# A change to a kernel

A Trainium2 kernel in raw Bass. Each change is traced through the code before it is run; then its result is given, and at the end why.

## The inputs

From the reference program:

~~~python
D_MODEL = 1024
BATCH = 1
SEQ = 1024
DEPTH = 1
MEM_LEN = 256
EXPAND = 2
D_MIX = EXPAND * D_MODEL
GLA_HEADS = 4
GLA_HEAD_K = 128
GLA_HEAD_V = 256
GLA_KEY_WIDTH = GLA_HEADS * GLA_HEAD_K
GLA_VAL_WIDTH = GLA_HEADS * GLA_HEAD_V
GLA_LOWRANK = 16
GLA_GATE_TAU = 16.0
HGRN_HEADS = 4
HGRN_HEAD_DIM = 128
HGRN_WIDTH = HGRN_HEADS * HGRN_HEAD_DIM
LB_FLOOR = 1e-30
XATTN_HEADS = 4
XATTN_HEAD_DIM = 128
XATTN_WIDTH = XATTN_HEADS * XATTN_HEAD_DIM
SPLIT_SIZES = (GLA_KEY_WIDTH, GLA_KEY_WIDTH, GLA_VAL_WIDTH, GLA_LOWRANK,
               HGRN_WIDTH, HGRN_WIDTH, HGRN_WIDTH,
               XATTN_WIDTH,
               D_MIX)
D_IN_PROJ = 6160
CHUNK = 16
NORM_EPS = 1e-6
PLE_DIM = 256
CHUNK_2 = 128
A_GROUPS = 8
A_GROUP_DIM = D_MODEL // A_GROUPS
A_WIDTH = A_GROUPS * A_GROUP_DIM
B_HEADS = 8
B_QK_DIM = 64
B_V_DIM = 2 * B_QK_DIM
B_QK_WIDTH = B_HEADS * 2 * B_QK_DIM
B_WIDTH = B_HEADS * B_V_DIM
Q_BLOCK = 128
ROPE_THETA = 10000.0
LN_EPS = 1e-5
RMS_EPS = 1e-5
def setup_inputs(seed=0):
    out = dict(first_inputs(seed))
    for name, value in second_inputs(seed + 1).items():
        if name != "x":
            out[name + "_2"] = value
    return out
def setup_inputs(seed=0):
    import zlib
    import numpy as np
    out = dict(_drawn_inputs(seed))
    spreads = {}
    factors = {'gla_b_gate': 3.449,
     'a_ln_g_2': 35.718,
     'a_ln_b_2': 64.0,
     'a_b_s_2': 8.0,
     'b_lam_q1_2': 3.693,
     'b_lam_k1_2': 8.0,
     'b_lam_q2_2': 64.0,
     'b_lam_k2_2': 64.0,
     'b_subln_g_2': 8.0}
    for name, (base, spread) in spreads.items():
        noise = np.random.default_rng([zlib.crc32(name.encode()), seed]).standard_normal(out[name].shape)
        drawn = base * np.exp(spread * noise) if base else spread * noise
        out[name] = __import__('jax').numpy.asarray(drawn.astype(out[name].dtype))
    for name, factor in factors.items():
        out[name] = (out[name] * factor).astype(out[name].dtype)
    return out
~~~

## The kernel

This version passes the check below. Parts that the changes do not touch are left out, as marked.

~~~python
from contextlib import ExitStack
import concourse.bass as bass
import concourse.mybir as mybir
import numpy as np
F32 = mybir.dt.float32
F32R = mybir.dt.float32r
I32 = mybir.dt.int32
ACT = mybir.ActivationFunctionType
ALU = mybir.AluOpType
AX = mybir.AxisListType
P = 128
TOK = 1024
D = 1024
KT = D // P
NT = TOK // P
HALF = 512
# ... lines 17 to 24 left out
HEADS = 4
# ... lines 26 to 51 left out
def build(nc, I, out):
# ... lines 53 to 67 left out
    with ctx:
# ... lines 69 to 72 left out
        ident = sb("ident", [P, P])
# ... lines 74 to 78 left out
        norm_half = sb("norm_half", [P, 4])
# ... lines 80 to 109 left out
        with ExitStack() as own:
# ... lines 111 to 122 left out
            ron = sb("rec_on", [P, 2, 2 * P], F32, own)
            rjunk = sb("rec_junk", [P, 2 * P], F32, own)
            rmx = sb("rec_mx", [P, 2, HALF], F32, own)
# ... lines 126 to 191 left out
        def bank(n, count=1):
            return ctx.enter_context(nc.psum_tensor(f"bank{n}", [P, count, HALF], F32))
        ps_gemm = [bank(0)[:, 0, :], bank(1)[:, 0, :]]
        ps_a = bank(2, 2)
        ps_b = bank(4, 2)
        ps_6, ps_7 = bank(6)[:, 0, :], bank(7)[:, 0, :]
        ps_fill = [ps_a[:, 0, :], ps_a[:, 1, :], ps_b[:, 0, :], ps_b[:, 1, :]]
# ... lines 199 to 462 left out
        def p0_sp(sp):
            sp.dma_start(mem_in[:], I["mem"].rearrange("(t p) d -> p t d", p=P)).then_inc(mem_ld, 16)
            for to, of in ((ident, "ident"), (cols, "cols"), (causal, "causal")):
# ... lines 466 to 520 left out
        def memory_out(dve, n):
            dve.wait_ge(mem_prod, n + 1)
            of = ps_6 if n % 2 == 0 else ps_7
# ... lines 524 to 546 left out
        def bounds_dve(dve):
            nc.vector.tensor_scalar(norm_half[:], cols[:, GLAN:GLAN + 4], 0.5, None, ALU.mult)
# ... lines 549 to 565 left out
        def memory_product(pe, n):
# ... lines 567 to 570 left out
            o = (ps_6 if n % 2 == 0 else ps_7)[:, 0:MEM]
# ... lines 572 to 577 left out
        def p0_pe(pe):
            pe.wait_ge(consts_in, 48)
            pe.wait_ge(scaled, MT)
            for k in range(KT):
                if k >= 4:
                    pe.wait_ge(mem_ev, k - 3)
                for t in range(MT):
                    last = nc.tensor.transpose(ps_fill[k % 4][:, t * P:(t + 1) * P],
                                               mem_in[:, t, k * P:(k + 1) * P], ident[:])
# ... lines 587 to 596 left out
        def fill_transposes(pe, x, n0, ready, before, halves_=range(2)):
            for n in range(halves_[0] * KT, (halves_[-1] + 1) * KT):
                fill_transpose(pe, x, n0, ready, before, n)
        def fill_transpose(pe, x, n0, ready, before, n):
# ... lines 601 to 605 left out
            for j in range(CH):
                last = nc.tensor.transpose(ps_fill[n % 4][:, j * P:(j + 1) * P],
                                           x[:, CH * h + j, k * P:(k + 1) * P], ident[:])
# ... lines 609 to 623 left out
        def p1_sp(sp):
# ... lines 625 to 635 left out
            load_values(sp, 0, gla, 0)
            load_values(sp, 0, gla, 1)
            all_stored(sp, gemm1)
            load_gate(sp, 0, gla, 0)
            load_gate(sp, 0, gla, 1)
        def p1_pe(pe):
            gemm_pe(pe, gemm1[:1], lambda k, h: h * KT + k)
            pe.wait_ge(gl_low, 1)
            for h in range(2):
                for k in range(KT):
                    ah, al = [x[:, k, h * HALF:(h + 1) * HALF] for x in (at_hi, at_lo)]
                    nc.tensor.matmul(ps_b[:, h, :], gl_hi[:, k, :], ah, start=(k == 0), stop=(k == KT - 1),
                                     skip_group_check=True)
                    last = nc.tensor.matmul(ps_b[0:96, h, :], gl_hi[:, k, 0:96], al, start=False, stop=(k == KT - 1),
# ... lines 650 to 656 left out
        def low_rank_gates(pe, h):
# ... lines 658 to 661 left out
            for n in range(2):
                last = nc.tensor.matmul((ps_a, ps_b)[h % 2][:, n, :], up_hi[:, h * P:(h + 1) * P],
                                        glrT[:, n * HALF:(n + 1) * HALF], start=True, stop=True)
            last.then_inc(z_prod, 1)
        def p1_act(act):
            gemm_act(act, gemm1[:1])
            for h in range(2):
                act.wait_ge(gl_prod, h + 1)
                nc.scalar.activation(glrT[:, h * HALF:(h + 1) * HALF], ps_b[:, h, :], ACT.Copy).then_inc(gl_out, 1)
# ... lines 671 to 681 left out
            for n in range(s.n):
                for i in range(4):
# ... lines 684 to 686 left out
                    if n == 1:
                        decays(act, 0, gla, i // 2, i % 2)
# ... lines 689 to 705 left out
        def gate_inputs(act, pair):
            for h in (2 * pair, 2 * pair + 1):
# ... lines 708 to 710 left out
                nc.scalar.activation(lz[:, h % 2, :], (ps_a, ps_b)[h % 2][:].rearrange("p a n -> p (a n)"),
                                     ACT.Identity, bias=cols[:, GLAB + h:GLAB + h + 1]).then_inc(z_in, 1)
        def gate_logs(act, pair, part):
            d = 4 * pair
            for h in range(2):
# ... lines 716 to 718 left out
                elif part == 1:
# ... lines 720 to 725 left out
        def forget_logs(act, head, part):
# ... lines 727 to 729 left out
                act.wait_ge(g_dve, d + 1)
                nc.scalar.activation(e, lt[0][:], ACT.Exp).then_inc(g_act, 1)
            elif part == 1:
                act.wait_ge(g_act, a + 1)
                nc.scalar.activation(e, e, ACT.Ln, bias=1.0).then_inc(g_act, 1)
            elif part == 2:
                act.wait_ge(g_dve, d + 5)
                nc.scalar.activation(k, k, ACT.Exp).then_inc(g_act, 1)
                nc.scalar.activation(e, e, ACT.Exp).then_inc(g_act, 1)
                act.wait_ge(g_act, a + 4)
                nc.scalar.activation(e, e, ACT.Ln, bias=1.0).then_inc(g_act, 1)
            else:
                act.wait_ge(g_dve, d + 8)
                act.dma_start(logg[(HEADS + head) * P:(HEADS + head + 1) * P, :], lg[0][:]).then_inc(g_st, 16)
                act.dma_start(hgk[(HEADS + head) * P:(HEADS + head + 1) * P, :], k).then_inc(k_st, 16)
        def p1_dve(dve):
            for h in range(2):
                dve.wait_ge(gl_out, h + 1)
                low = glrT[LOW_COPY, h * HALF:(h + 1) * HALF]
                nc.vector.tensor_tensor(low, ps_b[LOW_COPY, h, :], low.bitcast(F32), ALU.subtract).then_inc(gl_low, 1)
            for n in range(2):
                for h in range(2):
                    z = lz[:, h, :]
                    dve.wait_ge(z_in, 2 * n + h + 1)
                    if n:
                        dve.wait_ge(g_act, 4)
                    nc.vector.scalar_tensor_tensor(lt[h][:], z, -1.0, z, ALU.mult, ALU.min).then_inc(g_dve, 1)
                for h in range(2):
                    dve.wait_ge(g_act, 4 * n + h + 3)
                    if n:
                        dve.wait_ge(g_st, 32)
                    nc.vector.scalar_tensor_tensor(lg[h][:], lz[:, h, :], 0.0, le[h][:], ALU.min,
                                                   ALU.subtract).then_inc(g_dve, 1)
            first_dve(dve)
            dve.wait_ge(gl_ld, 48)
            with dve.Fori(0, HEADS) as it:
                a, d = 2 * HEADS, 2 * HEADS
                floor, diff, rest = [lbc[:, n, bass.ds(it, 1)] for n in (4, 5, 6)]
                z = lf[:, bass.ds(it, 1), :].rearrange("p o n -> p (o n)")
                t, e, g, k = lt[0][:], le[0][:], lg[0][:], lk[:]
                nc.vector.scalar_tensor_tensor(t, z, -1.0, z, ALU.mult, ALU.min).then_inc(g_dve, 1)
                dve.wait_ge(g_act, it * 5 + (a + 2))
                nc.vector.scalar_tensor_tensor(t, z, 0.0, e, ALU.min, ALU.subtract).then_inc(g_dve, 1)
                dve.wait_ge(g_dve, it * 8 + (d + 2))
                dve.wait_ge(k_st, it * 16 + 16)
                nc.vector.tensor_tensor(k, t, z, ALU.subtract).then_inc(g_dve, 1)
                dve.wait_ge(g_dve, it * 8 + (d + 3))
                nc.vector.tensor_scalar(z, t, diff, None, ALU.add).then_inc(g_dve, 1)
                dve.wait_ge(g_dve, it * 8 + (d + 4))
                nc.vector.scalar_tensor_tensor(e, z, -1.0, z, ALU.mult, ALU.min).then_inc(g_dve, 1)
                dve.wait_ge(g_dve, it * 8 + (d + 5))
                nc.vector.tensor_scalar(z, z, 0.0, None, ALU.max).then_inc(g_dve, 1)
                dve.wait_ge(g_dve, it * 8 + (d + 6))
                dve.wait_ge(g_st, it * 16 + 16 * HEADS)
                dve.wait_ge(g_act, it * 5 + (a + 5))
                nc.vector.scalar_tensor_tensor(g, z, floor, e, ALU.add, ALU.add).then_inc(g_dve, 1)
                nc.vector.tensor_scalar(k, k, rest, None, ALU.mult).then_inc(g_dve, 1)
            rec_mask(dve, 0, 0)
            rec_sum(dve, 0, 0)
            rec_place(dve, 0, 0)
        r_const, r_in_g = sem("r_const"), [sem("r_in_g0"), sem("r_in_g1")]
        r_in_b, r_in_qk, r_in_v = [[sem(f"{n}{h}") for h in range(2)] for n in ("r_in_b", "r_in_qk", "r_in_v")]
        r_b, r_D, r_E = (sem(n) for n in ("r_b", "r_D", "r_E"))
        r_Z, r_Zs, r_sc, r_kt = sem("r_Z"), sem("r_Zs"), sem("r_sc"), sem("r_kt")
        r_kTe = credited("r_kTe", "act", 1)
        r_kv = credited("r_kv", "pe", 1)
        r_S = credited("r_S", "dve", 7)
        r_M = credited("r_M", "dve", 2)
        r_C, r_Q = sem("r_C"), sem("r_Q")
        r_R = credited("r_R", "dve", 1)
        r_o = credited("r_o", "pe", 8)
        r_ss, r_rs = sem("r_ss"), sem("r_rs")
        r_on = credited("r_on", "act", 2)
        r_F = credited("r_F", "pe", 2)
        r_mx = credited("r_mx", "dve", 1)
        r_st = credited("r_st", "sp", 16)
        gate_th, gate_silu = sem("gate_th"), sem("gate_silu")
        class Mixer:
            def __init__(self, nv, scale, q, k, at):
                self.nv, self.scale, self.q, self.k, self.at = nv, scale, q, k, at
# ... lines 810 to 820 stand in the diff
        def rec_block(n):
            return gemm_rec[n // 2], 0, n % 2
        def rec_tile(n):
            return *rec_block(n // 4), n % 4
        def rec_tiles_of(head, c):
            n = (head * NT + c) * REC_PARTS
            return range(n // PARTS, (n + REC_PARTS) // PARTS)
        def beside_chunk(pe, head, c, parts):
            for n in parts:
                part = (head * NT + c) * REC_PARTS + n
                gemm_part(pe, *rec_tile(part // PARTS), part % PARTS)
        def half(h):
            return slice(h * HALF, (h + 1) * HALF)
        def load_gates(sp, head, h):
            sp.dma_start(rb[:, half(h)], logg[bass.ds(row_of(sp, head), P), half(h)]).then_inc(r_in_b[h], 16)
        def load_qk(sp, row, mixer, h):
            for to, of in ((rq, mixer.q), (rk, mixer.k)):
                sp.dma_start(to[:, half(h)], of[bass.ds(row, P), half(h)]).then_inc(r_in_qk[h], 16)
        def load_values(sp, head, mixer, h):
            w = mixer.nv * P
            col = head * w + mixer.at if isinstance(head, int) else sp.snap(head * w + mixer.at)
            sp.dma_start(rv[:, CH * h:CH * (h + 1), 0:w], tok1[half(h), bass.ds(col, w)].rearrange("(t p) n -> p t n", p=P)
                         ).then_inc(r_in_v[h], 16)
        def mixed(sp, head, mixer):
            w = mixer.nv * P
            return bass.ds(head * w + mixer.at if isinstance(head, int) else sp.snap(head * w + mixer.at), w)
        def load_gate(sp, head, mixer, h):
            rows = mixed(sp, head, mixer)
            sp.dma_start(rgt[:, h, 0:mixer.nv, :], feat1[GATE:GATE + 2 * D, half(h)][rows, :].rearrange("(v p) n -> p v n", p=P)
                         ).then_inc(r_in_g[h], 16)
        def block_stored(sp, block):
            for n in range(SLOTS):
                sp.wait_ge(stored[n], 16 * (REC_AT + block + 2))
        def gate_stored(sp, head):
            if 2 <= head < HEADS:
                block_stored(sp, head - 2)
            elif head >= HEADS:
                block_stored(sp, 3 + 4 * ((head - HEADS) // 2))
        def query_stored(sp, head):
            if head >= HEADS:
                block_stored(sp, 2 + 4 * ((head - HEADS) // 2))
        def value_stored(sp, head):
            if head >= HEADS:
                block_stored(sp, 4 + (head - HEADS) // 2)
        def store_mixed(sp, head, mixer, h):
            rows = mixed(sp, head, mixer)
            sp.dma_start(mixT[:, half(h)][rows, :].rearrange("(v p) n -> p v n", p=P), rmx[:, 0:mixer.nv, :]).then_inc(r_st, 16)
        def first_sp(sp):
            sp.wait_ge(g_st, 16 * HEADS)
            load_gates(sp, 0, 0)
            sp.dma_start(reset[:], I["reset"].partition_broadcast(P)).then_inc(r_const, 16)
            load_qk(sp, 0, gla, 0)
            load_gates(sp, 0, 1)
            load_qk(sp, 0, gla, 1)
            sp.dma_start(lmask[:].rearrange("p l n -> p (l n)"), I["lmask"]).then_inc(r_const, 16)
            sp.dma_start(upper[:], I["upper"]).then_inc(r_const, 16)
        def first_dve(dve):
            dve.wait_ge(r_const, 48)
            for n in range(4):
                exponents(dve, 0, gla, n // 2, n % 2)
            short_operands(dve, 0, gla, 0)
        def first_pool(pool):
            for u in range(2):
                operands(pool, 0, gla, u)
        def p2_sp(sp):
            sp.wait_ge(g_st, 16 * 2 * HEADS)
            sp.wait_ge(k_st, 16 * (HEADS + 1))
            every_head(sp, head_sp)
        def blocks_begun(head, h):
            n = (head * NT + CH * h) * REC_PARTS
            per = 4 * PARTS
            return range(-(-n // per), -(-(n + CH * REC_PARTS) // per))
        def block_of_head(sp, head, h):
            for n in blocks_begun(head, h):
                load_block(sp, REC_AT + n + 2)
        def head_sp(sp, head, mixer, after):
            block_of_head(sp, head, 0)
            if after:
# ... lines 899 to 904 stand in the diff
                sp.wait_ge(r_E, head * 16 + 16)
                load_gates(sp, head + 1, 1)
                sp.wait_ge(r_o, head * 8 + (4 + 8))
                value_stored(sp, head + 1)
                load_values(sp, head + 1, after, 0)
            sp.wait_ge(r_mx, head * 8 + (4 + 1))
            store_mixed(sp, head, mixer, 0)
            block_of_head(sp, head, 1)
            if after:
                gate_stored(sp, head + 1)
                load_gate(sp, head + 1, after, 0)
                sp.wait_ge(r_o, head * 8 + (7 + 8))
                load_qk(sp, row, after, 1)
                sp.wait_ge(r_o, head * 8 + (8 + 8))
                load_values(sp, head + 1, after, 1)
            if not after:
                sp.wait_ge(r_st, 16 * (2 * HEADS + 1))
                fill_load(sp, mix_slots, mixT[0:D, :], FILLED0, range(3))
                sp.wait_ge(gate_silu, 2 * 2 * HEADS)
                fill_load(sp, mix_slots, mixT[0:D, :], FILLED0, range(3, 4))
                sp.wait_ge(r_o, head * 8 + (6 + 8))
                sp.dma_start(cmk[:].rearrange("p h m -> p (h m)"), mk_dram).then_inc(c_mem, 16)
                block_stored(sp, REC_BLOCKS - 3)
                cross_queries(sp, 0)
                sp.wait_ge(r_R, head * 8 + (8 + 1))
                sp.dma_start(X[:, :, 0:HALF], I["x"].rearrange("(t p) d -> p t d", p=P)[:, :, 0:HALF]).then_inc(x_in, 16)
                sp.wait_ge(r_o, head * 8 + (8 + 8))
                sp.dma_start(cmv[:].rearrange("p t n -> p (t n)"), mv_dram).then_inc(c_values, 16)
# ... lines 933 to 938 stand in the diff
            store_mixed(sp, head, mixer, 1)
        def block_halves(ap, s):
            v = ap.rearrange("p (n a s) -> p n a s", a=2, s=s)
            return v[:, :, 0, :], v[:, :, 1, :]
        def unit_tokens(u):
            return slice(u * UNIT, (u + 1) * UNIT)
        def part_levels(part):
            return range(FIRST) if part == 0 else range(FIRST, LEVELS)
        def ahead(head, mixer, after, n):
            return (head, mixer, n // 2, n % 2) if n < 2 * UNITS else (head + 1, after, n // 2 - UNITS, n % 2)
        def exponents(dve, head, mixer, u, part):
            here = unit_tokens(u)
            if part == 0:
                dve.wait_ge(r_in_b[u // 2], head * 16 + 16)
                nc.vector.tensor_tensor_scan(rb[:, here], reset[:], rb[:, here], 0.0, ALU.mult, ALU.add).then_inc(r_b, 1)
                dve.wait_ge(r_b, head * 4 + (u + 1))
                dve.wait_ge(r_o, head * 8 + (2 * u + 2))
            for j in part_levels(part):
                s = P >> (j + 1)
                d1, d2 = block_halves(rZ[:, u, j, :], s)
                b1, b2 = block_halves(rb[:, here], s)
                mid = b1[:, :, s - 1:s].broadcast_to([P, UNIT // (2 * s), s])
                nc.vector.tensor_tensor(d1, mid, b1, ALU.subtract)
                last = nc.vector.tensor_tensor(d2, b2, mid, ALU.subtract)
            if part == 1:
                b3 = rb[:, here].rearrange("p (c n) -> p c n", n=P)
                last = nc.vector.tensor_tensor(rZ[:, u, KS, :].rearrange("p (c n) -> p c n", n=P),
                                               b3[:, :, P - 1:P].broadcast_to([P, 2, P]), b3, ALU.subtract)
            last.then_inc(r_D, 1)
            if part == 1:
                dve.wait_ge(r_in_qk[u // 2], head * 32 + 32)
                dve.wait_ge(r_E, head * 16 + (4 * u + 2))
                nc.vector.tensor_tensor(rZ[:, u, QS, :], rZ[:, u, QS, :], rq[:, here], ALU.mult).then_inc(r_Q, 1)
        def decays(act, head, mixer, u, part):
            here = unit_tokens(u)
            act.wait_ge(r_D, head * 8 + (2 * u + part + 1))
            z = rZ[:, u, 0:FIRST, :] if part == 0 else rZ[:, u, FIRST:KS + 1, :]
            nc.scalar.activation(z, z, ACT.Exp, scale=mixer.scale).then_inc(r_E, 1)
            if part == 0:
                nc.scalar.activation(rZ[:, u, QS, :], rb[:, here], ACT.Exp, scale=mixer.scale).then_inc(r_E, 1)
                ends = rb[:, here].rearrange("p (c n) -> p c n", n=P)[:, :, P - 1]
                act.wait_ge(r_S, head * 7 + min(2 * u + 2, 7))
                nc.scalar.activation(rdec[:, 2 * u:2 * u + 2], ends, ACT.Exp, scale=mixer.scale).then_inc(r_E, 1)
        def operands(pool, head, mixer, u):
            here = unit_tokens(u)
            pool.wait_ge(r_in_qk[u // 2], head * 32 + 32)
            pool.wait_ge(r_E, head * 16 + (4 * u + 1))
            level_operands(pool, u, here, 0).then_inc(r_Z, 1)
        def short_operands(dve, head, mixer, u):
            here = unit_tokens(u)
            dve.wait_ge(r_E, head * 16 + (4 * u + 4))
            level_operands(dve, u, here, 1)
            dve.tensor_tensor(rZ[:, u, KS, :], rZ[:, u, KS, :], rk[:, here], ALU.mult).then_inc(r_Zs, 1)
        def level_operands(eng, u, here, part):
            for j in part_levels(part):
                s = P >> (j + 1)
                z1, z2 = block_halves(rZ[:, u, j, :], s)
                k1, _ = block_halves(rk[:, here], s)
                _, q2 = block_halves(rq[:, here], s)
                eng.tensor_tensor(z1, z1, k1, ALU.mult)
                last = eng.tensor_tensor(z2, z2, q2, ALU.mult)
            return last
        def p2_pool(pool):
            every_head(pool, head_pool_rec)
        def head_pool_rec(pool, head, mixer, after):
            for c in range(NT):
                if c % 2 == 0 and (after or c + 4 < 2 * UNITS):
                    operands(pool, *ahead(head, mixer, after, c + 4)[:3])
                pool.wait_ge(r_ss, head * 8 + (c + 1))
                root(pool, small[:, 8 + c:9 + c], small[:, c:c + 1], E1, r_rs, head * 16 + (2 * c + 1))
        def low_after(dve, tile):
            if tile % 4 == 3:
                n = REC_AT + tile // 4 + 2
                split_low(dve, n // 2, n % 2)
        def p2_dve(dve):
            exponents(dve, 0, gla, 2, 0)
            dve.wait_ge(g_st, 16 * 2 * HEADS)
            every_head(dve, head_dve_rec)
        def head_dve_rec(dve, head, mixer, after):
            w = mixer.nv * P
            for c in range(NT):
                then = (head, c + 1) if c < NT - 1 else (head + 1, 0) if after else None
                if c % 2 == 0 and (after or c + 3 < 2 * UNITS):
                    short_operands(dve, *ahead(head, mixer, after, c + 3)[:3])
                if after or c + 5 < 2 * UNITS:
                    exponents(dve, *ahead(head, mixer, after, c + 5))
                if then:
                    rec_mask(dve, *then)
                if c % CH == 1:
# ... lines 1028 to 1033 stand in the diff
                    rec_sum(dve, *then)
                if c < NT - 1:
                    dve.wait_ge(r_kv, head * 7 + (c + 2))
                    dve.wait_ge(r_o, head * 8 + (c + 1 + 8))
                    if c == 0:
                        nc.vector.tensor_copy(rS[:, 0:w], ps_kv[:, 0:w]).then_inc(r_S, 1)
                    else:
                        nc.vector.scalar_tensor_tensor(rS[:, 0:w], rS[:, 0:w], rdec[:, c:c + 1], ps_kv[:, 0:w],
                                                       ALU.mult, ALU.add).then_inc(r_S, 1)
                if then:
                    rec_place(dve, *then)
                if head or c:
                    for n in rec_tiles_of(head - (c == 0), (c - 1) % NT):
                        low_after(dve, n)
                else:
# ... lines 1049 to 1056 stand in the diff
            nc.vector.tensor_tensor(rM, ps_a[:, c % 2, :].rearrange("p (l n) -> p l n", n=BLK), lmask[:],
                                    ALU.mult).then_inc(r_M, 1)
        def rec_sum(dve, head, c):
            dve.wait_ge(r_M, head * 8 + (c + 3))
            nc.vector.tensor_reduce(rC[:], rM[:, 0:LEVELS].rearrange("p l n -> p n l"), AX.X, ALU.add).then_inc(r_C, 1)
        def rec_place(dve, head, c):
            dve.wait_ge(r_C, head * 8 + (c + 1))
            dve.wait_ge(r_o, head * 8 + (c - 1 + 8))
            nc.vector.tensor_scalar(rsc[:, c % 2, 0:BLK], rC[:], upper[:, 0:1], None, ALU.mult)
            nc.vector.scalar_tensor_tensor(rsc[:, c % 2, BLK:P], rC[:], upper[:, 1:2], rM[:, LEVELS, :], ALU.mult,
                                           ALU.add).then_inc(r_R, 1)
        def gated(dve, head, mixer, c):
            if c % CH == 0:
                dve.wait_ge(gate_silu, head * 2 + c // CH + 1)
                dve.wait_ge(r_st, head * 32 + 16 * (c // CH + 1))
            dve.wait_ge(r_F, head * 8 + (c + 1 + 2))
# ... lines 1073 to 1079 stand in the diff
            act.wait_ge(r_in_g[h], head * 16 + 16)
            if head or h:
                act.wait_ge(gate_silu, head * 2 + h)
            nc.scalar.activation(rth[:, 0:mixer.nv, :], rgt[:, h, 0:mixer.nv, :], ACT.Tanh, scale=0.5).then_inc(gate_th, 1)
        def gate_product(dve, head, mixer, h):
            g = rgt[:, h, 0:mixer.nv, :]
            dve.wait_ge(gate_th, head * 2 + h + 1)
            nc.vector.scalar_tensor_tensor(g, rth[:, 0:mixer.nv, :], 1.0, g, ALU.add, ALU.mult).then_inc(gate_silu, 1)
        def p2_act(act):
            every_head(act, head_act_rec)
        def head_act_rec(act, head, mixer, after):
            w = mixer.nv * P
            for c in range(NT):
                if c + 1 < NT - 1:
                    rec_keys(act, head, c + 1)
                    if head == 0 and c == 0:
                        decays(act, 0, gla, 2, 0)
                elif c == NT - 1 and after:
                    rec_keys(act, head + 1, 0)
                if c:
                    normed(act, head, mixer, c - 1)
                act.wait_ge(r_o, head * 8 + (c + 1 + 8))
                nc.scalar.activation(rjunk[:, 0:w], r_banks[c % 2][:, 0:w], ACT.Square, scale=w ** -0.5,
                                     accum_out=small[:, c:c + 1]).then_inc(r_ss, 1)
                if after or c + 5 < 2 * UNITS:
                    decays(act, *ahead(head, mixer, after, c + 5))
                if c % CH == 0:
                    gate_tanh(act, head, mixer, c // CH)
                if c < NT - 1:
                    beside_results(act, head, c)
                if not after and c == NT - 2:
                    act.wait_ge(tile_done, 4 * (gemm_rec[-1].first + 2) + 7)
                    fill_high(act, mix_slots, 0, range(3))
            if not after:
                fill_high(act, mix_slots, 0, range(3, 4))
            normed(act, head, mixer, NT - 1)
            if after:
                beside_results(act, head, NT - 1)
            else:
                evacuate(act, *rec_tile(REC_BLOCKS * 4 - 1))
        def beside_results(act, head, c):
            for n in rec_tiles_of(head, c):
                evacuate(act, *rec_tile(n))
                if n % 4 == 3:
                    split_high(act, *rec_block(n // 4))
        def normed(act, head, mixer, c):
            w = mixer.nv * P
            act.wait_ge(r_rs, head * 16 + (2 * c + 2))
            act.wait_ge(r_F, head * 8 + (c + 1))
            nc.scalar.activation(ron[:, c % 2, 0:w], r_banks[c % 2][:, 0:w], ACT.Copy,
                                 scale=small[:, 8 + c:9 + c]).then_inc(r_on, 1)
        def rec_keys(act, head, c):
            act.wait_ge(r_kt, head * 7 + (c + 1))
            act.wait_ge(r_kv, head * 7 + (max(c - 1, 0) + 1))
            nc.scalar.activation(rkT[:, c % 2, :], ps_keys, ACT.Copy).then_inc(r_kTe, 1)
        def p2_pe(pe):
            rec_products(pe, 0, 0)
            every_head(pe, head_pe_rec)
        def head_pe_rec(pe, head, mixer, after):
            w = mixer.nv * P
            for c in range(NT):
                u, tok = c // 2, slice(c % 2 * P, (c % 2 + 1) * P)
                if c < NT - 1:
# ... lines 1143 to 1148 stand in the diff
                        pe.wait_ge(r_in_v[c // CH], head * 16 + 16)
                    pe.wait_ge(r_kTe, head * 7 + min(c + 3, NT))
                    pe.wait_ge(r_S, head * 7 + (c + 7))
                    nc.tensor.matmul(ps_kv[:, 0:w], rkT[:, c % 2, :], rv[:, c, 0:w], start=True, stop=True).then_inc(r_kv, 1)
                pe.wait_ge(r_on, head * 8 + (c + 1))
                o = r_banks[c % 2][:, 0:w]
                if c:
                    pe.wait_ge(r_S, head * 7 + (c + 7))
                    pe.wait_ge(r_Q, head * 4 + (u + 1))
                    nc.tensor.matmul(o, rZ[:, u, QS, tok], rS[:, 0:w], start=True, stop=False)
# ... lines 1159 to 1174 stand in the diff
            if c % 2 == 0:
# ... lines 1176 to 1181 stand in the diff
            for j in range(1, LEVELS):
                for b in range(2):
                    rows = slice(b * BLK, (b + 1) * BLK)
                    z = rZ[:, u, j, tok][:, rows]
                    nc.tensor.matmul(to[rows, j - 1, :], z, z, start=True, stop=True)
            for b in range(2):
                rows = slice(b * BLK, (b + 1) * BLK)
                here = slice(c * P + b * BLK, c * P + (b + 1) * BLK)
                last = nc.tensor.matmul(to[rows, LEVELS - 1, :], rk[:, here], rq[:, here], start=True, stop=True)
# ... lines 1191 to 1197 stand in the diff
        c_values, VALUES_BEFORE = r_in_v[0], 16 * 2 * HEADS
        c_nm, c_r, c_t, c_te, c_o, c_ss, c_f, c_F = (
            sem(n) for n in ("c_nm", "c_r", "c_t", "c_te", "c_o", "c_ss", "c_f", "c_F"))
        c_s, c_rs = sem("c_s"), sem("c_rs")
        c_e = credited("c_e", "act", 4)
        c_on = credited("c_on", "dve", 1)
        c_mx = credited("c_mx", "dve", 4)
        c_st = [credited(f"c_st{j}", "act", 16) for j in range(2)]
        x_in, bc_in, x2_st = sem("x_in"), sem("bc_in"), sem("x2_st")
        C_AT = GATE + 3 * 512
        XSCALE = P ** -0.5
        PAIRS = HEADS // 2
        def halves():
            return [(j, hf, 2 * j + hf) for j in range(2) for hf in range(2)]
        def p3_sp(sp):
            fill_load(sp, mix_slots, mixT[0:D, :], FILLED0, range(7, LOADS))
            cross_queries(sp, 1)
            cross_gates(sp, 1)
            beside_cross.weights(sp, 0)
            all_stored(sp, gemm_rec)
            for head in (2, 3):
                sp.wait_ge(c_mx, 2 * head + 2)
                cross_queries(sp, head)
                cross_gates(sp, head)
                if head == 2:
                    sp.dma_start(X[:, :, HALF:], I["x"].rearrange("(t p) d -> p t d", p=P)[:, :, HALF:]).then_inc(x_in, 16)
            beside_cross.weights(sp, 1)
            for j in range(2):
                sp.wait_ge(c_st[j], 16 * 2)
            for n in (0, 1, 2, 4, 5, 6):
                rest_load(sp, n)
        def cross_queries(sp, head):
            sp.dma_start(cq[:, head % 2, :], feat1[XQ + head * P:XQ + (head + 1) * P, :]).then_inc(c_in[head % 2], 16)
        def cross_gates(sp, head):
            sp.dma_start(cg[:, head % 2, :], feat1[C_AT + head * P:C_AT + (head + 1) * P, :]).then_inc(c_in_g[head % 2], 16)
        REST_SLOTS = {0: 0, 1: 1, 2: 2, 4: 3, 5: 0, 6: 1}
        def rest_load(sp, n):
            slot, h, rows = REST_SLOTS[n], n // 4, D + n % 4 * (2 * P)
            if n > 4:
                sp.wait_ge(fill_lo, FILLED1 + 2 * slot + 2)
            sp.dma_start(rest_slots[slot], mixT[rows:rows + 2 * P, half(h)].rearrange("(a p) n -> p a n", p=P)
                         ).then_inc(part_in[slot], 16)
        def rest_slice(n, a):
            return cmx[:, a, half(n // 4)] if n % 4 == 3 else rest_slots[REST_SLOTS[n]][:, a, :]
        def rest_high(act, loads):
            for n in loads:
                if n % 4 == 3:
                    act.wait_ge(c_mx, 4 + 2 * PAIRS + 3 + n // 4)
                else:
                    act.wait_ge(part_in[REST_SLOTS[n]], 16 * (5 if n > 4 else 4))
                for a in range(2):
                    nc.scalar.activation(at_hi[:, n % 4 * 2 + a, half(n // 4)], rest_slice(n, a), ACT.Copy).then_inc(fill_hi, 1)
        def rest_low(dve, loads):
            for n in loads:
                for a in range(2):
                    k, here = n % 4 * 2 + a, half(n // 4)
                    dve.wait_ge(fill_hi, FILLED1 + 2 * n + a + 1)
                    nc.vector.tensor_tensor(at_lo[:, k, here], rest_slice(n, a), at_hi[:, k, here].bitcast(F32),
                                            ALU.subtract).then_inc(fill_lo, 1)
        def cross_scores(pe, it, j, hf):
            n = 2 * j + hf
            if n == 0 and it == 0:
                pe.wait_ge(c_mem, 16)
            if hf == 0:
                pe.wait_ge(c_in[j], it * 16 + 16)
            pe.wait_ge(c_e, it * 16 + (4 * n + 4))
            for b in range(CH):
                t = CH * hf + b
                last = nc.tensor.matmul(ps_a[:, b // 2, (b % 2) * MEM:(b % 2 + 1) * MEM], cq[:, j, t * P:(t + 1) * P],
                                        cmk[:, it * 2 + j, :], start=True, stop=True)
            last.then_inc(c_s, 1)
        def p3_pe(pe):
            for it in range(PAIRS):
                for j, hf, n in halves():
                    beside_cross.products(pe, it, 4 * n, lambda k, h: FILLED0 + h * KT + k)
                    if n or it:
                        cross_scores(pe, it, j, hf)
                    beside_cross.products(pe, it, 4 * n + 1, lambda k, h: FILLED0 + h * KT + k)
                    pe.wait_ge(c_e, it * 16 + (4 * n + 8))
                    pe.wait_ge(c_on, it * 4 + (n + 1))
                    for b in range(CH):
                        for m in range(MT):
                            i = MT * b + m
                            last = nc.tensor.transpose(ps_b[:, i // 4, (i % 4) * P:(i % 4 + 1) * P],
                                                       cp[:, b, m * P:(m + 1) * P], ident[:])
# ... lines 1283 to 1296 left out
                    for b in range(CH):
                        last = nc.tensor.transpose(ps_7[:, b * P:(b + 1) * P], con[:, b, :], ident[:])
                    last.then_inc(c_F, 1)
        def p3_act(act):
            for it in range(PAIRS):
                for j, hf, n in halves():
# ... lines 1303 to 1308 left out
                    for b in range(CH):
                        nc.scalar.activation(cp[:, b, :], ps_a[:, b // 2, (b % 2) * MEM:(b % 2 + 1) * MEM], ACT.Exp,
# ... lines 1311 to 1318 left out
                    nc.scalar.activation(cpT[:].rearrange("p j m n -> p (j m n)"), ps_b[:].rearrange("p a n -> p (a n)"),
# ... lines 1320 to 1352 left out
        def p3_dve(dve):
            for it in range(PAIRS):
                for j, hf, n in halves():
# ... lines 1356 to 1360 left out
                    nc.vector.reduce_max(small[:, 0:4], ps_a[:].rearrange("p a (j m) -> p (a j) m", m=MEM),
# ... lines 1362 to 1395 left out
                    tok = slice(hf * HALF, (hf + 1) * HALF)
                    nc.vector.scalar_tensor_tensor(cmx[:, j, tok], ps_7, norm_half[:, 3:4], cg[:, j, tok], ALU.mult,
# ... lines 1398 to 1805 left out
        def rope_third(eng, x, swapped, ready, done, head, third):
# ... lines 1807 to 1810 left out
            elif third == 1:
# ... lines 1812 to 1877 left out
        def head_dve(dve, it, last_head):
            scores_max(dve, it, 0)
            for qb in range(NT):
# ... lines 1881 to 1895 left out
                elif not last_head:
# ... lines 1897 to 1915 left out
        def outputs_norm(dve, it, qb):
            dve.wait_ge(d_rs, it * 16 + (2 * qb + 2))
            dve.wait_ge(d_F, it * 8 + (qb + 1))
            nc.vector.tensor_scalar(don[:, qb % 2, :], ps_7[:, 0:P], small[:, 13:14], None, ALU.mult).then_inc(d_on, 1)
        def outputs_gate(dve, it, qb):
            dve.wait_ge(d_F, it * 8 + (qb + 3))
            tok = slice(qb * P, (qb + 1) * P)
            nc.vector.scalar_tensor_tensor(dy[:, tok], ps_6[:, 0:P], dlam[:, 6:7], dg[it % 2][:, tok], ALU.mult,
                                           ALU.mult).then_inc(d_y, 1)
        def scores_max(dve, it, qb):
            for m, ps in enumerate((ps_a, ps_b)):
# ... lines 1927 to 1976 left out
        def head_act(act, it):
# ... lines 1978 to 1980 left out
            for qb in range(NT):
# ... lines 1982 to 1994 left out
                elif it < B_HEADS - 1:
# ... lines 1996 to 2006 left out
                nc.scalar.activation(djunk[:], ps_7[:, 0:P], ACT.Square, scale=P ** -0.5,
# ... lines 2008 to 2016 left out
        def attention_exp(act, it, qb):
            act.wait_ge(d_a, it * 8 + (qb + 1))
            for m, ps in enumerate((ps_a, ps_b)):
# ... lines 2020 to 2033 left out
        def head_pe(pe, it):
# ... lines 2035 to 2037 left out
            for qb in range(NT):
# ... lines 2039 to 2043 left out
                for j in range((qb + 4) // 4):
# ... lines 2045 to 2048 left out
                    for b in range(w):
                        kb = 4 * j + b
                        last = nc.tensor.transpose(ps_6[:, b * P:(b + 1) * P], da[:, kb * P:(kb + 1) * P], ident[:])
# ... lines 2052 to 2060 left out
                for kb in range(qb + 1):
                    last = nc.tensor.matmul(ps_7[:, 0:P], daT[:, kb, :], dv[it % 2][:, kb, :], start=(kb == 0), stop=(kb == qb))
# ... lines 2063 to 2067 left out
        def outputs_transpose(pe, it, qb):
            pe.wait_ge(d_on, it * 8 + (qb + 2))
            pe.wait_ge(d_y, it * 8 + (qb + 1))
            nc.tensor.transpose(ps_6[:, 0:P], don[:, qb % 2, :], ident[:]).then_inc(d_F, 1)
        def attention_scores(pe, it, qb):
# ... lines 2073 to 2075 left out
            elif qb >= 2:
                pe.wait_ge(d_e, it * 16 + (2 * (qb - 1) + 2))
            for a in range(0, n, HALF):
                w = min(HALF, n - a)
                for i, (q, k) in enumerate(((dqh, dkh), (dqh, dkl), (dql, dkh))):
                    for m, ps in enumerate((ps_a, ps_b)):
# ... lines 2082 to 2177 left out
        def mixing_pool(pool, it, last):
            for p in range(2):
                if p == 0:
                    deviations(pool, it, 1)
                elif not last:
# ... lines 2183 to 2248 left out
        def branch_mixed(dve, it, j):
# ... lines 2250 to 2252 left out
            nc.vector.tensor_tensor(mix, (ps_a, ps_b)[j % 2][:].rearrange("p a (g n) -> p (a g) n", n=P), sbs[:], ALU.add).then_inc(s_vn, 1)
# ... lines 2254 to 2263 left out
        def p7_pe(pe):
            ready = lambda k, h: FILLED3 + h * KT + k
            with pe.Fori(0, LOOP) as it:
                for j in range(4):
# ... lines 2268 to 2272 left out
                    for g in range(8):
                        last = nc.tensor.matmul((ps_a, ps_b)[j % 2][:, g // 4, (g % 4) * P:(g % 4 + 1) * P],
# ... lines 2275 to 2289 left out
        def p9_sp(sp):
            for it in range(2):
                for n in range(8):
                    row, tok = it * (4 * P) + n // 2 * P, half(n % 2)
                    sp.wait_ge(m_out, it * 8 + (n + 1))
                    for to, of in ((mga, feat2[GA:GA + D, tok]), (mgb, feat2[GB:GB + D, tok]), (mpb, prodB[:, tok])):
# ... lines 2296 to 2331 left out
        def last_tile(pe, n):
# ... lines 2333 to 2336 left out
            for j in range(2):
                tok = slice((2 * i + j) * P, (2 * i + j + 1) * P)
                o = ps_gemm[n % 2][:, j * CB:(j + 1) * CB]
                for k in range(KT):
                    wh, wl, ah, al = w_hi[b][:, k, :], w_lo[b][:, k, :], at_hi[:, k, tok], at_lo[:, k, tok]
# ... lines 2342 to 2555 left out
def kernel(**inputs):
# ... lines 2557 to 2574 left out
    arrays = {
# ... lines 2576 to 2590 left out
        "ident": np.eye(P, dtype=np.float32),
# ... lines 2592 to 2599 left out
    feed, I = {}, {}
# ... lines 2601 to 2603 left out
        I[name] = nc.dram_tensor(f"in_{name}", v.shape, mybir.dt.from_np(v.dtype), kind="ExternalInput").ap()
# ... lines 2605 to 2608 left out
~~~

## The check

Each version is built for the chip and then run in the instruction-level simulator with its race detector on. The run must end, and the outputs must be finite and agree with the reference within bounds. A version can fail by a data race, a semaphore race, a deadlock, NaN or inf, wrong values, a read of memory that it has not written, or a refusal by the build. The simulator fills memory that was never written with NaN and refuses most reads of bytes that still belong to an earlier tile.

## Change 1, to the kernel above

~~~diff
--- before.py
+++ after.py
@@ -810,11 +810,13 @@
         gla = Mixer(2, 1.0 / TAU, feat1[Q1:, :], feat1[K1:, :], 0)
         hgrn = Mixer(1, 1.0, feat1[HQ - HEADS * P:, :], hgk, HEADS * P)
         r_banks = (ps_b[:, 1, :], ps_6)
-        ps_keys, ps_kv = ps_b[:, 0, 0:P], ps_b[:, 0, 2 * P:]
+        ps_keys, ps_kv = ps_7[:, 0:P], ps_b[:, 0, 0:2 * P]
         def every_head(eng, body):
             for head in range(2 * HEADS):
                 body(eng, head, gla if head < HEADS else hgrn,
                      None if head == 2 * HEADS - 1 else gla if head < HEADS - 1 else hgrn)
+        def mixer_of(head):
+            return gla if head < HEADS else hgrn
         REC_AT = gemm_rec[0].first
         REC_BLOCKS = sum(s.n for s in gemm_rec)
         REC_PARTS = REC_BLOCKS * 4 * PARTS // (2 * HEADS * NT)
@@ -899,6 +901,9 @@
                 row = row_of(sp, head + 1)
                 sp.wait_ge(r_E, head * 16 + 8)
                 load_gates(sp, head + 1, 0)
+            if head:
+                head_left(sp, head - 1, mixer_of(head - 1), mixer)
+            if after:
                 query_stored(sp, head + 1)
                 sp.wait_ge(r_o, head * 8 + (3 + 8))
                 load_qk(sp, row, after, 0)
@@ -933,6 +938,9 @@
                 block_stored(sp, REC_BLOCKS - 2)
                 cross_gates(sp, 0)
                 fill_load(sp, mix_slots, mixT[0:D, :], FILLED0, range(4, 7))
+            if not after:
+                head_left(sp, head, mixer, after)
+        def head_left(sp, head, mixer, after):
             sp.wait_ge(r_mx, head * 8 + (8 + 1))
             if after:
                 load_gate(sp, head + 1, after, 1)
@@ -1028,6 +1036,8 @@
                     gate_product(dve, head, mixer, c // CH)
                 if c >= 2:
                     gated(dve, head, mixer, c - 2)
+                elif head:
+                    gated(dve, head - 1, mixer_of(head - 1), NT - 2 + c)
                 if not then:
                     fill_low(dve, mix_slots, FILLED0, range(3))
                 if then:
@@ -1049,8 +1059,9 @@
                     split_low(dve, REC_AT // 2, 1)
             if not after:
                 fill_low(dve, mix_slots, FILLED0, range(3, 4))
-            gated(dve, head, mixer, NT - 2)
-            gated(dve, head, mixer, NT - 1)
+            if not after:
+                gated(dve, head, mixer, NT - 2)
+                gated(dve, head, mixer, NT - 1)
         def rec_mask(dve, head, c):
             dve.wait_ge(r_sc, head * 8 + (c + 1))
             dve.wait_ge(r_R, head * 8 + (c + 1))
@@ -1073,7 +1084,7 @@
             tok = slice(c % CH * P, (c % CH + 1) * P)
             for v in range(mixer.nv):
                 n = v if mixer is gla else HGN - GLAN
-                last = nc.vector.scalar_tensor_tensor(rmx[:, v, tok], ps_7[:, v * P:(v + 1) * P], norm_half[:, n:n + 1],
+                last = nc.vector.scalar_tensor_tensor(rmx[:, v, tok], turned(head, c)[:, v * P:(v + 1) * P], norm_half[:, n:n + 1],
                                                       rgt[:, c // CH, v, tok], ALU.mult, ALU.mult)
             last.then_inc(r_mx, 1)
         def gate_tanh(act, head, mixer, h):
@@ -1143,6 +1154,10 @@
                     rec_products(pe, head, c + 1)
                 elif after:
                     rec_products(pe, head + 1, 0)
+                if c >= 2:
+                    rec_turn(pe, head, mixer, c - 2)
+                elif head:
+                    rec_turn(pe, head - 1, mixer_of(head - 1), NT - 2 + c)
                 beside_chunk(pe, head, c, range(REC_PARTS - 1))
                 if c < NT - 1:
                     if c % CH == 0:
@@ -1159,16 +1174,22 @@
                 pe.wait_ge(r_R, head * 8 + (c + 2))
                 nc.tensor.matmul(o, rsc[:, c % 2, :], rv[:, c, 0:w], start=(c == 0), stop=True).then_inc(r_o, 1)
                 beside_chunk(pe, head, c, range(REC_PARTS - 1, REC_PARTS))
-                if c:
-                    rec_turn(pe, head, mixer, c - 1)
             if not after:
+                rec_turn(pe, head, mixer, NT - 2)
+                pe.wait_ge(r_mx, head * 8 + (NT - 1))
                 cross_scores(pe, 0, 0, 0)
-            rec_turn(pe, head, mixer, NT - 1)
+                rec_turn(pe, head, mixer, NT - 1)
+        LAST_TURNS = 2 * HEADS * NT - 2
+        def turned(head, c):
+            return ps_a[:, c % 2, :] if head * NT + c < LAST_TURNS else ps_7
         def rec_turn(pe, head, mixer, c):
             pe.wait_ge(r_on, head * 8 + (c + 3))
-            pe.wait_ge(r_mx, head * 8 + (c + 1))
+            if head * NT + c < LAST_TURNS:
+                pe.wait_ge(r_M, head * 8 + (c + 3))
+            else:
+                pe.wait_ge(r_mx, head * 8 + (c + 1))
             for v in range(mixer.nv):
-                last = nc.tensor.transpose(ps_7[:, v * P:(v + 1) * P], ron[:, c % 2, v * P:(v + 1) * P], ident[:])
+                last = nc.tensor.transpose(turned(head, c)[:, v * P:(v + 1) * P], ron[:, c % 2, v * P:(v + 1) * P], ident[:])
             last.then_inc(r_F, 1)
         def rec_products(pe, head, c):
             u, tok = c // 2, slice(c % 2 * P, (c % 2 + 1) * P)
@@ -1176,6 +1197,8 @@
                 pe.wait_ge(r_Z, head * 4 + (u + 1))
                 pe.wait_ge(r_Zs, head * 4 + (u + 1))
             pe.wait_ge(r_M, head * 8 + (c + 1))
+            if head * NT + c >= 4:
+                pe.wait_ge(r_mx, head * 8 + (c - 2))
             to = ps_a[:, c % 2, :].rearrange("p (l n) -> p l n", n=BLK)
             z = rZ[:, u, 0, tok]
             nc.tensor.matmul(to[:, LEVELS, :], z, z[:, BLK:P], start=True, stop=True)
@@ -1191,7 +1214,6 @@
             last.then_inc(r_sc, 1)
             if c < NT - 1:
                 pe.wait_ge(r_kTe, head * 7 + (c + 1))
-                pe.wait_ge(r_S, head * 7 + (max(c, 1) + 6))
                 nc.tensor.transpose(ps_keys, rZ[:, u, KS, tok], ident[:]).then_inc(r_kt, 1)
         c_in, c_mem = [sem("c_in0"), sem("c_in1")], sem("c_mem")
         c_in_g, GATES_IN_BEFORE = r_in_g, 16 * 2 * HEADS
~~~

### Trace

1. The diff, hunk by hunk.
- `ps_keys` moves to bank 7 (`ps_7[:, 0:P]`). `ps_kv` moves to columns 0:256 of bank 4. `mixer_of` is new.
- `head_sp`: the tail (wait on `r_mx`, gate load, store of half 1) becomes `head_left`, run inside the next head, and at the end for the last head.
- `head_dve_rec`: the last two `gated` calls of a head move into the next head at c = 0 and 1; the last head keeps them at its end.
- `gated` reads `turned(head, c)`: bank `ps_a[:, c % 2]`, or `ps_7` for the final two chunks.
- `head_pe_rec`: `rec_turn` of chunk c-2 now follows `rec_products` of chunk c+1; at the end the turns of chunks 6 and 7 surround `cross_scores`.
- `rec_turn`: it waits on `r_M` in place of `r_mx`, except for the final two.
- `rec_products`: a wait on `r_mx` is added when `head * NT + c >= 4`, and the `r_S` wait before the key transpose goes.

2. Semaphore arithmetic, with g = head*8 + c. `r_M` has 2 credits and `rec_mask` adds 1 per chunk, so mask g brings it to g+3; `rec_sum` agrees (`r_M >= head * 8 + (c + 3)`). `r_mx` has 1 credit, so gated g gives g+2. `r_F` and `r_on` have 2 credits, so g gives g+3. `r_R` has 1, so place g gives g+2.

3. Keys and kv. The key transpose of chunk c waits `r_kTe >= head*7 + c + 1`, which means that ACT has copied the previous keys out of bank 7. kv alone now uses bank 4, and its matmul still waits `r_S >= head*7 + c + 7`, so DVE has read the previous kv. The removed `r_S` wait kept the key transpose off bank 4 while DVE read it; the keys have left that bank, so its removal closes.

4. Can `rec_products` overwrite a turn not yet read? Chunk g writes bank g%2. The last turn there before it is g-4, issued one PE iteration earlier. `r_mx >= g-2` means gated g-4 is complete. For g < 4 no turn precedes. Closed. The old scores there (chunk g-2) are covered by `r_M >= g+1`.

5. Can `rec_turn` overwrite scores not yet masked? PE iteration c issues turn g-2 into bank g%2. That bank holds the scores of chunk g, written in iteration c-1. The reader is `rec_mask` of g, so the needed value is `r_M >= g+3`. The new wait, with its own index g-2, is `r_M >= g+1`: only mask g-2. `rec_products` of g+1 already waited for g+2, mask g-1. The `r_M` wait is two chunks short, so another edge must supply the order.

6. Middle trip, head 1, c = 3 (g = 11). `rec_products` of 12 waits `r_mx >= 10`, gated 8. DVE runs gated 8 in its iteration for c = 2, after `rec_mask(dve, *then)` of chunk 11. The Trainium skill's TensorE page describes VectorE's queue as strict FIFO, and its VectorE page says that the next op does not start until the pipe empties, so gated 8 complete means mask 11 has read. Turn 9 is then ordered. At a head boundary (head 1, c = 0), `r_mx >= 7` is gated 5, after mask 8; turn 6 is ordered too. The steady state rests on the `r_mx` wait, not on `r_M`.

7. First trip with a turn: head 0, c = 2. `rec_products(pe, 0, 3)` has g = 3, so `if head * NT + c >= 4` is false and no `r_mx` wait runs. It waits `r_M >= 4` (mask 1) and, for keys, `r_kTe >= 4` (ACT keys 2). Then `rec_turn(0, 0)` waits `r_on >= 3` (normed 0) and `r_M >= 3` (mask 0). It writes `ps_a[:, 0, 0:256]`, where `rec_products(pe, 0, 2)` put scores in iteration 1. Mask 2 reads that bank.

8. Does an indirect path reach mask 2? DVE runs it in iteration 1, after `exponents` part 6. The previous output matmul on PE waits `r_R >= 3`, place 1, which is in DVE iteration 0. `r_S >= 8` is the copy in iteration 0. `r_Zs >= 2` is `short_operands` for u = 1, also iteration 0.
ACT's normed 0 waits `r_rs` and `r_F >= 1`. Before it ACT has done decays 5 (`r_D >= 6`, DVE iteration 0) and keys 2. Decays 6 and its `r_D` follow normed 0, and even exponents 6 precede mask 2. Pool's root 0 follows operands for u = 2, which wait on `r_E >= 9` from decays 4. None needs mask 2. The body of `gemm_part` is left out; its weights come from `split_low`, and the printed `low_after` calls serve a block two further on.

9. Timing at that trip. After place 1 DVE still has `split_low`, then a scan and the subtractions of exponents 6, before mask 2. PE after output 1 needs part of a projection, the products of chunk 3, and then the turn. Nothing holds it, so TensorE can write bank 2 before or during DVE's read. The PSUM page of the Trainium skill says TensorE write against VectorE read on one bank and quadrant is not arbitrated and raises a collision.

10. Last trip: head 7, c = 7. There is no next chunk, so `rec_products` is not called and its `r_mx` wait is absent. `rec_turn(7, 5)` has index 61, below `LAST_TURNS` = 62, so it goes to `ps_a[:, 1, :]`, holding the scores of chunk 63. Its wait is `r_M >= 64`, mask 61. Earlier, products of 63 waited `r_mx >= 61`, gated 59, which follows mask 62 only; output 62 waited place 62, still DVE iteration 5. Mask 63 belongs to iteration 6. The same gap opens again.

11. Remaining places. For deadlock: gated g in DVE iteration c = g+2 needs turn g, issued by PE in that iteration after products g+3, whose `r_mx` need is gated g-1, one DVE iteration back. Normed g needs turn g-2, earlier on PE. No cycle.
The delayed store: gated 0 of a head waits `r_st >= head*32 + 16`, which needs the previous head's half 1 store. `head_left` issues it after gated 7 of that head, at DVE c = 1, before gated 0 at c = 2. This closes.
Final turns: turn 62 in `ps_7` waits `r_mx >= 63`, gated 61; keys 62 were copied before kv 62 by its `r_kTe` wait. Turn 63 waits `r_mx >= 64`, gated 62. `cross_scores` follows `r_mx >= 63`, so turn 61 in `ps_a` has been read. Closed.

12. Weighing. The earliest fault is turn 0 against mask 2 on bank 2; turn 61 against mask 63 repeats it. Both are missing order on every schedule, and wrong scores would only be a consequence. The forecast is a data race in PSUM, found at the first turn.

Verdict before the run: it fails with a data race (chance of passing: 7 in 100).

### Result

The version failed with a data race.

~~~text
PsumBankConflict: PSUM bank conflict (core 0): PE WRITE(bank2) and the earlier DVE READ(bank2) both use PSUM bank 2, partitions 0-31, and nothing orders them: the earlier instruction is DVE instruction #180 and engine PE is only synchronized with DVE instructions through #169.
Prior Instruction I-6289 : DVE TensorTensor wait:S[r_R]>=3 out=[dt.float32@fill_set+1024:[[2048, 128], [1, 512]]] in=[dt.float32@bank2_set:[[1024, 128], [1, 512]], dt.float32@lmask_set:[[512, 128], [1, 512]]] op=AluOpType.mult  update:S[r_M]++1
Current Instruction I-12727 :  PE Matmult wait:S[r_M]>=3 out=[dt.float32@bank2_set:[[1024, 128], [1, 128]]] in=[dt.float32@ident_set:[[128, 128], [1, 128]], dt.float32@rec_on_set:[[512, 128], [1, 128]]] start_tensor_calc=True stop_tensor_calc=True is_transpose=True tile_size=(128, 128) tile_position=(0, 0) 
~~~

## Trying a fix

Step 5 of the trace found this fault. DVE instruction #180, waiting `r_R` >= 3, is mask 2 reading bank 2; PE's transpose waiting `r_M` >= 3 is turn 0, and #169 is the last DVE instruction it is ordered after. Turn c needs mask c+2, a count of c+5.

~~~diff
--- before.py
+++ after.py
@@ -1186,5 +1186,5 @@
             pe.wait_ge(r_on, head * 8 + (c + 3))
             if head * NT + c < LAST_TURNS:
-                pe.wait_ge(r_M, head * 8 + (c + 3))
+                pe.wait_ge(r_M, head * 8 + (c + 5))
             else:
                 pe.wait_ge(r_mx, head * 8 + (c + 1))
~~~

Turn 0 now waits for 5, mask 2, and turn 61 for 66, exactly the 2 credits plus 64 masks. Mask g comes in DVE iteration g-1 and needs scores g and place g-1, both fed by earlier PE work, so no cycle appears. A second fault could still show in the moved keys or the delayed `head_left`, where left-out waits in the block loads matter; the traced counts there hold, so passing is likely. Chance of passing: 86 in 100.

The patched version passed the check.

The pass confirms that no order is missing at either end of the run: turn 0 now follows mask 2, and turn 61 follows mask 63. The patched version was not run on a chip. The patch cures the fault and keeps the whole change. It gives up only the overlap of a turn with the mask that still reads the same bank. `turned` places no other write in `ps_a`, so no second place needs mending.

## Why change 1 failed

The deciding rule is the Trainium skill's PSUM page: TensorE writing and VectorE reading one bank and quadrant at once is not arbitrated. It raises an error and the read mostly gets wrong data, so a run on the chip would go wrong whenever the two overlap. If turn 0 lands before mask 2 reads, there is no collision, but the transposed outputs have replaced scores that mask 2 still needs.

The blamed read stood in the passing kernel too. There the turns wrote `ps_7` behind an `r_mx` wait, and `ps_a` held only scores in this phase.

The trace in hindsight. The forecast of a data race before the run was right. Step 5 decided it, and step 7 named the very pair that the message reports.

Step 6 leans on a page for more than it gives: "the next op does not start until the pipe empties". The VectorE page adds that a next op that is not held starts earlier, so that clause cannot carry the order; the strict FIFO queue is what remains.

Step 8 rested partly on the left-out body of `gemm_part`; the message's account of how far PE is synchronized settles that nothing there orders mask 2. Step 10's second gap, turn 61 against mask 63, recounts correctly (64 asked, 66 needed), but no run showed it as a failure. The patched version does not have it.

To carry over. When any write moves into a PSUM bank shared with another buffer, recompute the wait from the chunk whose data that bank holds at that moment, and test the first and last trips, where a neighbouring wait may be absent.
